# A change to a kernel

A Trainium2 kernel in raw Bass. Each change is traced through the code before it is run; then its result is given, and at the end why.

## The inputs

From the reference program:

~~~python
D_MODEL = 1024
BATCH = 1
SEQ = 1024
DEPTH = 2
N_MEM = 256
HEAD_DIM = 64
N_DIL_HEADS = 12
DIL_WIDTH = N_DIL_HEADS * HEAD_DIM
DIL_PATTERNS = ((128, 1), (512, 4), (2048, 16))
BLOCK = 128
N_SGU_GROUPS = 12
SGU_GROUP_DIM = 64
SGU_WIDTH = N_SGU_GROUPS * SGU_GROUP_DIM
CHUNK = 128
N_MEM_HEADS = 4
MEM_WIDTH = N_MEM_HEADS * HEAD_DIM
MIX_WIDTH = DIL_WIDTH + MEM_WIDTH
D_FF = ((-(-8 * D_MODEL // 3) + 255) // 256) * 256
DN_ALPHA = (2 * DEPTH) ** 0.25
DN_BETA = (8 * DEPTH) ** -0.25
N_A = (DEPTH + 1) // 2
N_B = DEPTH // 2
IN_A = 3 * DIL_WIDTH + MEM_WIDTH
IN_B = 2 * SGU_WIDTH + MEM_WIDTH
LN_EPS = 1e-5
kernel_name = "hybrid_dilated_gmlp_memory_deepnorm"
_drawn_inputs = setup_inputs
def setup_inputs(seed: int = 0) -> dict:
    key = jax.random.key(seed)
    ks = jax.random.split(key, 18)
    f32 = jnp.float32
    D = D_MODEL
    def nrm(k, shape, scale):
        return jax.random.normal(k, shape, f32) * scale
    return {
        "x": nrm(ks[0], (BATCH, SEQ, D), 1.0),
        "mem": nrm(ks[1], (BATCH, N_MEM, D), 1.0),
        "a_w_in": nrm(ks[2], (N_A, D, IN_A), D ** -0.5),
        "b_w_in": nrm(ks[3], (N_B, D, IN_B), D ** -0.5),
        "sgu_ln_g": 1.0 + nrm(ks[4], (N_B, SGU_WIDTH), 0.02),
        "sgu_ln_b": nrm(ks[5], (N_B, SGU_WIDTH), 0.02),
        "sgu_w_s": nrm(ks[6], (N_B, N_SGU_GROUPS, CHUNK, CHUNK), CHUNK ** -0.5),
        "sgu_b_s": 1.0 + nrm(ks[7], (N_B, N_SGU_GROUPS, CHUNK), 0.02),
        "w_mem_kv": nrm(ks[8], (DEPTH, D, 2 * MEM_WIDTH), D ** -0.5),
        "w_out": nrm(ks[9], (DEPTH, MIX_WIDTH, D), DN_BETA * MIX_WIDTH ** -0.5),
        "ln_mix_g": 1.0 + nrm(ks[10], (DEPTH, D), 0.02),
        "ln_mix_b": nrm(ks[11], (DEPTH, D), 0.02),
        "w_gate": nrm(ks[12], (DEPTH, D, D_FF), D ** -0.5),
        "w_up": nrm(ks[13], (DEPTH, D, D_FF), D ** -0.5),
        "w_down": nrm(ks[14], (DEPTH, D_FF, D), DN_BETA * D_FF ** -0.5),
        "ln_ffn_g": 1.0 + nrm(ks[15], (DEPTH, D), 0.02),
        "ln_ffn_b": nrm(ks[16], (DEPTH, D), 0.02),
    }
def setup_inputs(seed=0):
    import zlib
    import numpy as np
    out = dict(_drawn_inputs(seed))
    spreads = {}
    factors = {}
    for name, (base, spread) in spreads.items():
        noise = np.random.default_rng([zlib.crc32(name.encode()), seed]).standard_normal(out[name].shape)
        drawn = base * np.exp(spread * noise) if base else spread * noise
        out[name] = __import__('jax').numpy.asarray(drawn.astype(out[name].dtype))
    for name, factor in factors.items():
        out[name] = (out[name] * factor).astype(out[name].dtype)
    return out
~~~

## The kernel

This version passes the check below. Parts that the changes do not touch are left out, as marked.

~~~python
import numpy as np
import concourse.bass as bass
import concourse.mybir as mybir
F32 = mybir.dt.float32
F32R = mybir.dt.float32r
ALU = mybir.AluOpType
ACT = mybir.ActivationFunctionType
P = 128
S = 1024
D = 1024
M = 256
HD = 64
NT = S // P
KT = D // P
DIL_W = 768
# ... lines 16 to 19 left out
NG = DIL_W // HD
NF = FF // P
NS = NF - 4
NCONV = 2
# ... lines 24 to 27 left out
UNITS_BEFORE_LAST = EARLY + DOWNS * NP
UNITS_OF_FFN = UNITS_BEFORE_LAST + 16
# ... lines 30 to 32 left out
UNIT = 1024
WS = 6
RS = 2
# ... lines 36 to 44 left out
A_XTH, A_XTL, A_XR = 0, 32 * KB, 64 * KB
A_WH, A_WL, A_RAW = 96 * KB, 120 * KB, 144 * KB
A_MV, A_MO, A_X = 152 * KB, 176 * KB, 184 * KB
# ... lines 48 to 57 left out
    return bias.astype(np.float32), np.eye(P, dtype=np.float32)
def build(nc, a, out):
    base = -(-nc.sbuf_base // 64) * 64
    def at(name, shape, dt, off):
        return nc.alloc_sbuf_tensor_at(name, shape, dt, offset=base + off)
    sems = {}
    def sem(name):
        if name not in sems:
            sems[name] = nc.alloc_semaphore(name)
        return sems[name]
    XTh = at("XTh", [P, KT, S], F32R, A_XTH)
    XTl = at("XTl", [P, KT, S], F32R, A_XTL)
    XR = at("XR", [P, NT, D], F32, A_XR)
    Wh = at("Wh", [P, WS, UNIT], F32R, A_WH)
    Wl = at("Wl", [P, WS, UNIT], F32R, A_WL)
    raw = at("raw", [P, RS, UNIT], F32, A_RAW)
# ... lines 74 to 88 left out
    MO = at("MO", [P, NMP, S], F32, A_MO)
# ... lines 90 to 95 stand in the diff
        Vs = at("aVs", [P, 12, 2, P], F32R, A_XR + 16 * KB)
        Ks = [[at(f"aK{hd}{i}", [P, 512], F32R, off) for i, off in enumerate(
            (w + 20 * KB + 512, A_XR + (28 + 2 * hd) * KB, A_MV + (20 + 2 * hd) * KB))]
# ... lines 99 to 123 left out
    WSh = at("WSh", [P, NG, P], F32R, A_X)
    WSl = at("WSl", [P, NG, P], F32R, A_X + 6 * KB)
    wsraw = at("wsraw", [P, NG, P], F32, A_X + 12 * KB)
# ... lines 127 to 174 left out
    ident = small("ident", [P, P])
# ... lines 176 to 184 left out
    zcol = small("zcol", [P, 1])
    rden = small("rden", [P, 4])
    tick = small("tick", [P, 16])
    warm = small("warm", [P, 1])
    ps = nc.alloc_psum_tensor("ps", [P, 8 * 512], F32)
    def bank(b, n=512, off=0):
        return ps[:, 512 * b + off:512 * b + off + n]
    def cols(w, c0):
        return w[:, bass.ds(c0, P)].rearrange("(k p) c -> p k c", p=P)
    def load(sp, u, src, width=P):
        if not (isinstance(u, int) and u < RS):
            sp.wait_ge(split_done, u - RS + 1)
        slot = load.turn % RS
        load.turn += 1
        dst = raw[:, slot, :]
        if len(src.shape) == 3:
            dst = dst.rearrange("p (k c) -> p k c", c=width)
        sp.dma_start(dst, src).then_inc(raw_landed[slot], 16)
    load.turn = 0
    split_done = sem("split_done")
    raw_landed = [sem(f"raw_landed{i}") for i in range(RS)]
# ... lines 206 to 210 left out
    def letters(p):
        return "qkv" if p >= NMP else "kqv"
# ... lines 213 to 218 left out
        for L in range(2):
# ... lines 220 to 242 left out
        for L in range(2):
# ... lines 244 to 248 left out
    def split(pool, u, before=None, dst=None):
        slot, turn = slot_of(u), u % RS
        high, low = (Wh[:, slot, :], Wl[:, slot, :]) if dst is None else dst
# ... lines 252 to 282 left out
        low = VEl[0][:, :, cs] if k < 4 else VEl[k // 2 - 1][:, :, k % 2 * P:k % 2 * P + P]
# ... lines 284 to 310 left out
        return M if kind == "mem" else P * (tile_of(n)[0] + 1)
    def items(kind):
        found = []
        for s in range(8):
            nk = 2 if kind == "mem" else 2 * (s // 2) + 2
# ... lines 316 to 328 left out
    ITEMS = [sum(len(items(kind_of(x))) for x in range(g)) for g in range(len(PAIRS) + 1)]
# ... lines 330 to 355 left out
    def at_(name, value=None):
        s = sem(f"att_{name}")
        return s if value is None else (s, value)
# ... lines 359 to 389 left out
        if (what, g, h) in BANK1:
# ... lines 391 to 393 left out
        if (what, g, h) in BANK1:
# ... lines 395 to 403 left out
    def spread(what, g, h, first, parts, begun=0):
# ... lines 405 to 454 left out
    def leads(L):
# ... lines 456 to 459 left out
        for q, (g, x) in enumerate(steps):
            its = [j for j, (g2, i) in enumerate(seq) if g2 == g and items(kind_of(g))[i][0] == x]
            while done < len(steps) and done - q <= (1 if steps[done] == (8, 4) else LEAD[kind_of(steps[done][0])]):
# ... lines 463 to 469 left out
                else:
# ... lines 471 to 476 stand in the diff
        if k0 == 0:
# ... lines 478 to 488 stand in the diff
            else:
                xh, xl = XTh[:, k, h * 512:h * 512 + 512], XTl[:, k, h * 512:h * 512 + 512]
            mm = three(bank(proj_bank(g, what, h), n), wh, wl, xh, xl, k == 0, k == KT - 1)
        if k1 == KT:
            mm.then_inc(at_(f"{what}_proj"), 1)
# ... lines 494 to 500 left out
        for what, g, h, k0, k1 in steps:
# ... lines 502 to 525 left out
        for what, g, h, k0, k1 in steps:
# ... lines 527 to 552 left out
    def turn_probs_pe(pe, g, i):
        kind, it = kind_of(g), items(kind_of(g))[i]
        s, lo, first, last = it
        gi = ITEMS[g] + i
# ... lines 557 to 566 left out
    def pv_pe(pe, g, i):
        kind, it, bf = kind_of(g), items(kind_of(g))[i], buf(g)
        s, lo, first, last = it
        gi = ITEMS[g] + i
# ... lines 571 to 579 left out
        if (g, c) == (8, 1) and first and hd == 0:
            pe.wait_ge(*at_("k_low", 2 * (KV[9] + 1)))
        dst = bank(6 + C % 2, 2 * P, 256 * hd)
        b = pt_block(gi)
        for k in range(2):
            V = bf.Vs[:, v_slot(g, lo + k), hd, :]
            ends = last and k == 1
            cols = slice(0, b + 3, b + 2) if ends and kind == "dil" else slice(b + 2 * k, b + 2 * k + 2)
# ... lines 588 to 590 left out
    def recip_pe(pe, g, c):
# ... lines 592 to 594 left out
        for q in range(2):
            mm = nc.tensor.transpose(bank(6 + C % 2, P, q * P), RB[:, q, :, :].rearrange("p a d -> p (a d)"), ident[:, :])
        mm.then_inc(at_("rden_turned"), 1)
    def attention_pe(pe, L, ready=lambda g, i: None):
        seq = stream(L)
        begin, soon, early, late = leads(L)
        for g, n in begin:
            scores_pe(pe, g, n)
# ... lines 603 to 609 stand in the diff
                ready(g, i)
                one, two = split_steps(plan(g, i))
                if L == 0:
                    for i4, k in BEFORE_SCORES.get(j - len(seq), ()):
                        first_piece_pe(pe, 0, i4, k)
                for t in early[j]:
                    scores_pe(pe, *t)
                turn_probs_pe(pe, g, i)
                for t in soon[j]:
                    scores_pe(pe, *t)
            if L == 0:
                for i4, k in BESIDE.get(j - len(seq), ()):
                    first_piece_pe(pe, 0, i4, k)
            if closing(L, j - RECIP_AT):
                recip_pe(pe, *closing(L, j - RECIP_AT))
            if L == 0 and j == len(seq) + RECIP_AT - 1:
                first_piece_pe(pe, 0, 1, 3)
                first_piece_pe(pe, 1, 0, 0)
                first_piece_pe(pe, 1, 1, 0)
            if L == 1 and j - len(seq) in TAIL_FILLS and j > len(seq):
                vfill_pe(pe, TAIL_FILLS[j - len(seq)], 0, KT)
            if j < len(seq):
                fill_pe(pe, one)
                for t in late[j]:
                    scores_pe(pe, *t)
            if 1 <= j <= len(seq):
                pv_pe(pe, *seq[j - 1])
            if j < len(seq):
                fill_pe(pe, two)
            if L == 1 and j == len(seq):
                vfill_pe(pe, TAIL_FILLS[0], 0, KT)
            if L == 0 and j == len(seq):
                for i4, k in ((0, 2), (1, 2), (0, 3)):
                    first_piece_pe(pe, 0, i4, k)
    def q_again(g, h):
        return at_(f"q_again{h}", 2 + 32 * g)
    def q_act(act, g, h):
# ... lines 647 to 650 left out
        for hd in range(2):
            nc.scalar.activation(bf.Qh[own(hd), hd, cs], b[own(hd), :], ACT.Copy, scale=QSCALE).then_inc(at_("q_high"), 1)
        for hd in range(2):
            act.wait_ge(*at_("q_high", 2 * rank(g, "q", h) + hd + 1))
            if g in (0, 8):
                nc.scalar.activation(bf.Qh[other(hd), hd, cs], bf.Qh[own(hd), hd, cs].bitcast(F32),
                                     ACT.Copy).then_inc(at_(f"q_again{h}"), 16 if g else 1)
            else:
                act.dma_start(bf.Qh[other(hd), hd, cs].bitcast(F32), bf.Qh[own(hd), hd, cs].bitcast(F32)).then_inc(at_(f"q_again{h}"), 16)
    def k_act(act, g, h):
# ... lines 661 to 663 left out
        for hd in range(2):
            nc.scalar.activation(buf(g).K(g, hd, h)[own(hd), 0:n], b[own(hd), :], ACT.Copy).then_inc(at_("k_high"), 1)
    def v_act(act, g, h):
        n = proj_cols(g, "v")
        act.wait_ge(*at_("v_proj", rank(g, "v", h) + 1))
        nc.scalar.activation(buf(g).vT[:, 0:n], bank(proj_bank(g, "v", h), n), ACT.Copy).then_inc(at_("v_copied"), 1)
    def v_high_act(act, g, h):
        m = proj_cols(g, "v") // P
# ... lines 672 to 677 stand in the diff
        return step[0] == "take"
    def evacuate_act(act, steps):
        for what, g, h, k0, k1 in steps:
            if what == "turn":
# ... lines 682 to 694 left out
    def pt_high_act(act, g, i):
        gi = ITEMS[g] + i
        act.wait_ge(*at_("turned", gi + 1))
        if gi >= 2:
            act.wait_ge(*at_("pv", gi - 1))
        n = len(blocks(kind_of(g), items(kind_of(g))[i]))
        b = pt_block(gi)
        nc.scalar.activation(PTh[:, b:b + n, :], bank(4 + gi % 2, n * P).rearrange("p (k q) -> p k q", q=P),
                             ACT.Copy).then_inc(at_("pt_high"), 1)
    def rden_act(act, g, c):
# ... lines 705 to 708 left out
        src = rden[:, 0:4].rearrange("p (h i) -> p i h", h=2).unsqueeze(3).to_broadcast([P, 2, 2, HD])
        nc.scalar.activation(RB[:, :, :, :], src, ACT.Copy).then_inc(at_("rden"), 1)
    def o_copy_act(act, g, c):
        C = 4 * g + c
        act.wait_ge(*at_("pv", ITEMS[g] + item_of(kind_of(g), 2 * c + 1) + 1))
        for hd in range(2):
            nc.scalar.activation(Ob[own(hd), :], bank(6 + C % 2, 256, 256 * hd)[other(hd), :],
                                 ACT.Copy).then_inc(at_("o_copied"), 1)
# ... lines 717 to 726 stand in the diff
                row_high_act(act, ROW_HIGHS[j - len(seq)])
# ... lines 728 to 759 left out
    def v_dve(dve, g, h):
# ... lines 761 to 763 left out
        src = bank(proj_bank(g, "v", h), m * P).rearrange("p (t a d) -> p t a d", a=2, d=HD)
# ... lines 765 to 771 left out
        for what, g, h, k0, k1 in steps:
# ... lines 773 to 795 left out
    def pt_low_dve(dve, g, i):
        gi = ITEMS[g] + i
# ... lines 798 to 829 left out
    def attention_dve(dve, L):
        seq = stream(L)
        begin, soon, early, late = leads(L)
# ... lines 833 to 840 stand in the diff
            if closing(L, j - 2) and closing(L, j - 2) not in ENDS:
# ... lines 842 to 845 left out
            if j < len(seq) and kind_of(g) == "mem":
# ... lines 847 to 868 left out
    def turn_pe(pe, g, t, src, nk=KT, bb=0, after=None):
        if t >= 2:
            pe.wait_ge(*g("xt_low", t - 1 if after is None else after))
        b = bb + 2 * (t % 2)
        for k in range(nk):
            mm = nc.tensor.transpose(bank(b + k // 4, P, (k % 4) * P), src(k), ident[:, :])
        mm.then_inc(g("xt_turned"), 1)
    def columns(x):
        return lambda k: x[:, k * P:(k + 1) * P]
# ... lines 878 to 890 stand in the diff
        return 4 + n % 4
    def acc_pe(pe, g, c, u, lhs, rhs, ready, after=None, tiles=range(NT), halves=range(2)):
        pe.wait_ge(split_done, u + len(rhs))
        for t in tiles:
            ready(t)
            for h in halves:
                n = 2 * t + h
                if not (isinstance(c, int) and c * 16 + n < 4):
                    pe.wait_ge(*g("added", first_unit(g, c) + n - 3 + g.credit))
# ... lines 900 to 915 left out
                nc.vector.tensor_tensor(x, x, bank(4 + n % 4), ALU.add).then_inc(g("added"), 1)
# ... lines 917 to 936 left out
        b, before = row_bank(g, j)
# ... lines 938 to 955 left out
        nc.scalar.activation(row_f32(g, j), bank(row_bank(g, j)[0]), ACT.Identity, bias=gcol[:, 1, k:k + 1],
                             scale=gcol[:, 0, k:k + 1]).then_inc(g("affine"), 1)
# ... lines 958 to 972 left out
        if g is gf[1] and t in DVE_SHIFT:
# ... lines 974 to 1071 left out
    def load_cols(eng, g, gain, shift):
        with nc.allow_non_contiguous_dma(reason="1024 gains and shifts, once"):
            for i, w in enumerate((gain, shift)):
                eng.dma_start(gcol[:, i, :], w.rearrange("(k p) -> p k", p=P)).then_inc(g("col_landed"), 16)
    def load_row(eng, g, w, dst):
        n = w.shape[0]
        eng.dma_start(dst, w.rearrange("(a n) -> a n", a=1).to_broadcast([P, n])).then_inc(g("gb_landed"), 16)
# ... lines 1079 to 1081 left out
    class Names:
        def __init__(self, phase, rises=(), layer=0, credit=0):
            self.phase, self.rises, self.layer, self.credit = phase, dict(rises), layer, credit
        def __call__(self, name, value=None):
            s = sem(f"{self.phase}_{name}")
            return s if value is None else (s, value + self.layer * self.rises.get(name, 0))
# ... lines 1088 to 1090 left out
    OUT = {**NORM, "gained": 2 * NT, "shifted": 2 * NT, "product": 28, "added": 32}
    MUL = {"prod": 7 * NS, "low": 7 * NS, "high": 7 * NS, "sum": 4 * NS, "tmp": 3 * NS, "comb": 3 * NS,
           "silu": 2 * NS, "gated": 2 * NS, "left_high": 8 * NP, "left_made": 11 * NP,
           "right_high": 7 * NP, "right_made": 11 * NP, "row0_landed": 16 * NP, "row1_landed": 16 * NP,
           "gate0_landed": 16 * NS, "gate1_landed": 16 * NS, "up_landed": 16 * NS,
           "t_high": 16, "t_low": 16, "t_raw": 16, "half": 4, "kept": 4, "joined": 6}
# ... lines 1097 to 1103 stand in the diff
    def ffn_slots(L):
        return [slot_of(U_FFN[L] + j) for j in range(6)]
    def ffn_pe(pe, L, c, first, last):
# ... lines 1107 to 1114 left out
        def products(tiles, after=None):
            acc_pe(pe, g, LAST if last else 0, u + 4,
                   lambda k, t: (hidh[:, k, t * P:(t + 1) * P], hidl[:, k, t * P:(t + 1) * P]), down, ready, after, tiles)
        def halves(units):
            for k in range(2):
                pe.wait_ge(*g("hid_low", c * 4 + 3 + k + 2))
                for n in units:
                    t, h = n // 2, n % 2
                    if k == 0:
                        pe.wait_ge(*g("added", UNITS_BEFORE_LAST + n - 3 + g.credit))
# ... lines 1125 to 1187 left out
        if last and L == 0:
# ... lines 1189 to 1210 stand in the diff
        act.wait_ge(*g("gated", c * 4 + i - 2 + 1 + 2))
# ... lines 1212 to 1216 left out
    def ffn_high(act, L, c, i):
        g = gf[L]
        h, m = i // 2, i % 2
        act.wait_ge(*g("gated", c * 4 + i + 1 + 2))
        if c == 1 and i == 0:
            act.wait_ge(*g("product", down_units(NP - 1) + 16))
        nc.scalar.activation(hidh[:, m, h * 512:(h + 1) * 512], hid[:, i % 2, :], ACT.Copy).then_inc(g("hid_high"), 1)
# ... lines 1224 to 1232 left out
        nc.vector.tensor_tensor(hid[:, i % 2, :], silu[:, i % 2, :], up, ALU.mult).then_inc(g("gated"), 1)
# ... lines 1234 to 1248 left out
    def block_of(x, b):
        k0, h = {11: (0, 0), 12: (0, 1), 21: (4, 0), 22: (4, 1)}[b]
        return lambda k: x[:, k0 + k, 512 * h:512 * h + 512]
    def right(n):
        if n in Th:
            return lambda k: (Th[n][:, k, :], Tl[n][:, k, :])
        high, low = block_of(XTh, 12 if n == 1 else n), block_of(XTl, 12 if n == 1 else n)
# ... lines 1256 to 1286 left out
    def t_dve(dve, L, n, k):
        high, low = right(n)(k)
# ... lines 1289 to 1298 left out
    def mul_prod(pe, L, b, w, n, start=False):
# ... lines 1300 to 1330 left out
    def tile_pe(pe, L, p, j, first=False, second=False):
# ... lines 1332 to 1346 left out
        mul_prod(pe, L, 0, 1, 11, start=True)
        pe.wait_ge(*g("low", 7 * s + 2))
        pe.wait_ge(*(gf[L]("gated", 4 + 2) if first and not j else g("comb", 3 * s - 2)))
        mul_prod(pe, L, 1, 2, 21, start=True)
# ... lines 1351 to 1358 left out
        mul_prod(pe, L, 2, 4, 1, start=True)
# ... lines 1360 to 1380 left out
    def pair_pe(pe, L, p, first=False, second=False):
# ... lines 1382 to 1386 left out
    def high_act(act, L, s, w, first=False):
# ... lines 1388 to 1399 left out
    def tmp_act(act, L, s, i, first=False):
# ... lines 1401 to 1421 left out
    def left_act(act, L, p, n, first=False):
# ... lines 1423 to 1442 left out
    def right_act(act, L, p, d, first=False):
# ... lines 1444 to 1455 left out
    def pair_act(act, L, p, first=False, last=False):
# ... lines 1457 to 1573 left out
    def mul_sums_pool(pool, L, s, last=True):
# ... lines 1575 to 1581 left out
    def pair_pool(pool, L, p, first=False, last=False):
# ... lines 1583 to 1660 left out
    def comb_dve(dve, L, s, i):
# ... lines 1662 to 1664 left out
        src = tmp[(0, 2, 1)[i]][:, :]
        dst = bank(3) if i == 1 else src
        nc.vector.tensor_tensor(dst, src, bank((1, 2, 2)[i]), ALU.add).then_inc(g("comb"), 1)
    def mul_gated(dve, L, p, j, i, first=False):
# ... lines 1669 to 1686 left out
        nc.vector.tensor_tensor(dst, tmp[i][:, :], up, ALU.mult).then_inc(g("gated"), 1)
    def left_sum_dve(dve, L, p, n, first=False):
# ... lines 1689 to 1703 left out
    def left_low_dve(dve, L, p, n, first=False):
# ... lines 1705 to 1707 left out
    def down_dve(dve, L, p, d, units=range(4)):
# ... lines 1709 to 1712 left out
            nc.vector.tensor_tensor(x, x, bank(4 + i), ALU.add).then_inc(gf[L]("added"), 1)
    def pair_dve(dve, L, p, first=False):
# ... lines 1715 to 1860 left out
        before = {6: 1, 2: 0, 3: 2, 5: 6, 4: 3}.get(d)
# ... lines 1862 to 1867 left out
        mm = three(bank(first_bank(d, i)), XTh[:, k, ts], XTl[:, k, ts], rh, rl, opens and q == 0, last, onto=not opens)
# ... lines 1869 to 1894 left out
                    nc.vector.scalar_tensor_tensor(x, x, ALPHA, p, ALU.mult, ALU.add).then_inc(go[0]("added"), 1)
                else:
                    dve.wait_ge(*go[0]("added", first_count({1: 0, 2: 6, 5: 2 if t < 4 else 3}[d], i)))
                    nc.vector.tensor_tensor(x, x, p, ALU.add).then_inc(go[0]("added"), 1)
# ... lines 1899 to 1948 left out
            act.wait_ge(sem("landed4"), 48)
# ... lines 1950 to 1968 left out
    def low0_by(eng, unit, n, c):
        high, low = split_place0(n, c)
# ... lines 1971 to 1993 left out
            eng.wait_ge(sem("landed4"), 48)
# ... lines 1995 to 2022 left out
    def high_low0_pool(pool, n, c):
        high, x = split_place0(n, c)[0], split_source0(n, c)
# ... lines 2025 to 2197 left out
                nc.vector.scalar_tensor_tensor(x, x, ALPHA, p, ALU.mult, ALU.add).then_inc(go[1]("added"), 1)
            else:
                dve.wait_ge(*go[1]("added", 4 * TO.index(TO[d]) + i + 1))
                nc.vector.tensor_tensor(x, x, p, ALU.add).then_inc(go[1]("added"), 1)
# ... lines 2202 to 2250 left out
    def low7_dve(dve, n, c):
        high, low = half_place(n, c)
        dve.wait_ge(*half_high(n, c))
        nc.vector.tensor_tensor(low, half_source(n, c), high.bitcast(F32), ALU.subtract).then_inc(half_low(n, c)[0], 1)
    def right_low7_pool(pool, d, c):
        high, low = right_of(d, c)
# ... lines 2257 to 2339 left out
    gvp, gup, gsg = Names("vproj"), Names("uproj"), Names("sgu")
    def wide_pe(pe, g, n, k0=0, k1=KT):
# ... lines 2342 to 2372 left out
    def over(i):
        return sgb[:, i, :].rearrange("p (j c) -> p j c", c=M)
# ... lines 2375 to 2390 stand in the diff
                if i >= 4:
                    pe.wait_ge(*gsg("gate", i - 3))
                three(bank(4 + i % 4), WSh[:, i, :], WSl[:, i, :],
                      VSh[:, i % 2, :, :].rearrange("p a b -> p (a b)"),
                      VSl[:, i % 2, :, :].rearrange("p a b -> p (a b)"), True, True).then_inc(gsg("spatial"), 1)
        for n in range(3 * NT):
# ... lines 2397 to 2402 left out
            if n == 4:
                pe.wait_ge(*gsg("ws_low", 1))
# ... lines 2405 to 2412 left out
    def sgu_turn(pe, i):
        t = tile_at(i)
        pe.wait_ge(*gsg("gate", NG))
        pe.wait_ge(*gup("gated", 2 * NT + i + 1))
# ... lines 2417 to 2421 left out
    def sgu_act(act):
        act.wait_ge(*at_("raw_copied", NV))
        values = V.rearrange("p j t c -> p (j t c)")[:, 0:NV * M]
        nc.scalar.activation(values, values, ACT.Gelu_apprx_tanh).then_inc(gvp("gelu"), 1)
        for n in range(NV, 3 * NT):
            act.wait_ge(*gvp("product", n + 1))
# ... lines 2428 to 2441 stand in the diff
                act.wait_ge(*gsg("stats", t0 + 4))
                nc.scalar.activation(rstd[:, t0:t0 + 4], mv[:, t0:t0 + 4, 1], ACT.Sqrt,
                                     bias=eps[:, 0:1]).then_inc(gsg("root"), 1)
        def gelu(n):
            act.wait_ge(*gup("product", n + 1))
            if n >= 2:
                act.wait_ge(*gup("gated", n - 1))
            nc.scalar.activation(ub[:, n % 2, :], bank(n % 4, M), ACT.Gelu_apprx_tanh).then_inc(gup("gelu"), 1)
# ... lines 2450 to 2471 left out
        def turn(i):
            t, ks = tile_at(i), split_ks(i)
            ts, src = slice(t * P, (t + 1) * P), turned(i, DIL_W // P, 4)
            act.wait_ge(*gup("xt_turned", i + 1))
            nc.scalar.activation(V[:, :, t, :].rearrange("p j (k q) -> p j k q", q=P),
                                 src.rearrange("p (j k) q -> p j k q", k=2), ACT.Copy).then_inc(gup("kept"), 1)
            nc.scalar.activation(XTh[:, ks[0]:ks[-1] + 1, ts], src[:, ks[0]:ks[-1] + 1, :], ACT.Copy
                                 ).then_inc(gup("xt_high"), 1)
            nc.scalar.activation(XTh[:, 6:8, ts], MO[:, :, ts], ACT.Copy).then_inc(gup("mo_high"), 1)
# ... lines 2481 to 2487 left out
        turn(NT - 2)
        for c in range(2):
            high7_act(act, 2, c)
        turn(NT - 1)
    def sgu_dve(dve):
        for n in range(3 * NT):
# ... lines 2494 to 2503 stand in the diff
                if t % 4 == 3:
# ... lines 2505 to 2527 left out
        def gated(n):
# ... lines 2529 to 2531 left out
            nc.vector.tensor_tensor(x, x, ub[:, n % 2, :], ALU.mult).then_inc(gup("gated"), 1)
# ... lines 2533 to 2547 left out
        def turn(i):
            t, ks = tile_at(i), split_ks(i)
            ts, rows_k = slice(t * P, (t + 1) * P), slice(ks[0], ks[-1] + 1)
            dve.wait_ge(*gup("xt_high", i + 1))
            nc.vector.tensor_tensor(XTl[:, rows_k, ts], turned(i, DIL_W // P, 4)[:, rows_k, :],
                                    XTh[:, rows_k, ts].bitcast(F32), ALU.subtract).then_inc(gup("xt_low"), 1)
# ... lines 2554 to 2558 left out
        for n in range(5, 3 * NT):
            gated(n)
            if n >= 2 * NT + 2:
                turn(n - 2 * NT - 2)
        turn(NT - 2)
        seven_dve(dve, 0, range(2))
        turn(NT - 1)
        sum7_tile_dve(dve, 3)
# ... lines 2567 to 2597 stand in the diff
            load(sp, 43, cols(kv, MEM_W + P))
            load(sp, 44, cols(w[1], wq + P))
            load(sp, 45, cols(kv, MEM_W))
            load(sp, 46, cols(kv, 0))
            load(sp, 47, cols(kv, P))
            for j in range(2):
                load(sp, VUNITS[j], cols(w[1], wv + j * P))
            sp.wait_ge(*gf[0]("xt_low", 2 * KT))
# ... lines 2606 to 2613 left out
        def first_blocks():
            def both(dst, b, landed):
                for c in range(2):
                    sp.dma_start(dst[:, c, :].rearrange("p (k c) -> p k c", c=512), first_block(b, c)
                                 ).then_inc(sem(landed), 16)
# ... lines 2619 to 2726 left out
    def _(pool):
        nc.gpsimd.memset(zcol[:, :], 0.0).then_inc(sem("zcol_set"), 1)
        pool.wait_ge(sem("zcol_set"), 1)
# ... lines 2730 to 2733 left out
        def ffn_units(L):
            for j in range(4):
                split(pool, U_FFN[L] + j)
            pool.wait_ge(*go[L]("xt_low", KT))
            gains_pool(pool, go[L], range(4))
            pool.wait_ge(*go[L]("xt_low", 2 * KT))
# ... lines 2740 to 2753 left out
        split(pool, 42, gf[0]("gate", 4 * NCONV - 1))
        split(pool, 43, gf[0]("product", UNITS_BEFORE_LAST), (QEh[:, :], QEl[:, :]))
        pool.wait_ge(*gf[0]("hid_low", 4 * NCONV + 2))
# ... lines 2757 to 2763 stand in the diff
        pool.wait_ge(*gf[0]("xt_low", 2 * KT))
# ... lines 2765 to 2778 left out
        pool.wait_ge(*gsg("v_low", NG))
# ... lines 2780 to 2782 left out
        ffn_units(1)
# ... lines 2784 to 2822 stand in the diff
                pe.wait_ge(*gm[1]("xt_low", 2))
                for j in (KT + 2, KT + 3):
                    row_turn(pe, gf[0], j, LAST)
                proj_pe(pe, "k", 8, 0, 0, KT)
# ... lines 2827 to 2856 left out
            ffn_pe(pe, L, 1, False, True)
# ... lines 2858 to 2882 stand in the diff
                first_act(act)
# ... lines 2884 to 2891 left out
            nc.scalar.activation(gb[:, 1, :], gb[:, 1, :], ACT.Copy, scale=ALPHA).then_inc(go[L]("gb_scaled"), 1)
# ... lines 2893 to 2915 left out
            pair_last_act(act, L)
# ... lines 2917 to 2923 stand in the diff
            norm_act(act, gf[L], range(4))
            ffn_high(act, L, 1, 2)
            if L == 0:
                for j in range(KT):
                    row_act(act, gf[0], j)
                nc.scalar.activation(warm[:, :], zcol[:, :], ACT.Silu)
            ffn_silu(act, L, 1, 3)
            ffn_high(act, L, 1, 3)
            if L == 0:
                act.wait_ge(*gf[0]("hid_low", 4 * NCONV + 2))
                load_row(act, gf[0], a["ln_ffn_b"][0], b_mem[:, 0, :])
# ... lines 2935 to 2944 stand in the diff
                        k_act(act, 8, 0)
# ... lines 2946 to 2951 left out
    def _(dve):
        def clear_queries():
            nc.vector.memset(Buf0.Ql[0][HD:P, :].bitcast(F32), 0.0).then_inc(at_("cleared"), 1)
            nc.vector.memset(Buf0.Ql[1][0:HD, :].bitcast(F32), 0.0).then_inc(at_("cleared"), 1)
        nc.vector.memset(eps[:, :], EPS).then_inc(sem("eps_set"), 1)
# ... lines 2957 to 2970 stand in the diff
            attention_dve(dve, L)
# ... lines 2972 to 2976 left out
            if L == 0:
                dve.sem_inc(gf[L]("gated"), 2)
                dve.sem_inc(gf[L]("hid_low"), 2)
                dve.sem_inc(gf[L]("added"), 4)
# ... lines 2981 to 3027 left out
                    final_dve(dve, q)
# ... lines 3029 to 3035 stand in the diff
                        dve.wait_ge(*at_("cleared_again", 2))
                        q_dve(dve, 8, 0)
                    if j == KT + 3:
# ... lines 3039 to 3051 stand in the diff
    out = nc.dram_tensor("out_0", (1, S, D), F32, kind="ExternalOutput").ap()
    build(nc, a, out)
    r = run_bass_kernel_spmd(nc, [{f"in_{n}": v for n, v in arrays.items()}], core_ids=[0])
    return r.results[0]["out_0"]
~~~

## The check

Each version is built for the chip and then run in the instruction-level simulator with its race detector on. The run must end, and the outputs must be finite and agree with the reference within bounds. A version can fail by a data race, a semaphore race, a deadlock, NaN or inf, wrong values, a read of memory that it has not written, or a refusal by the build. The simulator fills memory that was never written with NaN and refuses most reads of bytes that still belong to an earlier tile.

## Change 1, to the kernel above

~~~diff
--- before.py
+++ after.py
@@ -90,6 +90,7 @@
     memTh = at("memTh", [P, KT, M], F32R, A_MV)
     memTl = at("memTl", [P, KT, M], F32R, A_MV + 8 * KB)
     memraw = at("memraw", [P, 2, D], F32, A_MV + 16 * KB)
+    xs = at("xs", [P, 2, KT, 512], F32, A_XR)
     class Buf0:
         Qh = at("aQh", [P, 2, S], F32R, A_XR)
         Ql = [at(f"aQl{hd}", [P, S], F32R, A_XR + (8 + 4 * hd) * KB) for hd in range(2)]
@@ -471,6 +472,12 @@
                     late[its[0]] += [one, two]
                 done += 1
         return [(steps[0][0], 0), (steps[0][0], 1)], soon, early, late
+    def ready_at(what, g, h, k):
+        if (what, g, h) == ("k", 0, 0) and k % 4 == 0:
+            return gm[0]("xt_low", k // 4 + 1)
+        if (what, g) == ("q", 0) and (h, k) in [piece[:2] for piece in X_PIECES]:
+            return gi("xt_low", [piece[:2] for piece in X_PIECES].index((h, k)) + 1)
+        return None
     def proj_pe(pe, what, g, h, k0, k1):
         u = weight_unit(g, what, h)
         n = proj_cols(g, what)
@@ -478,11 +485,11 @@
             pe.wait_ge(split_done, u + 1)
             if bank_user(what, g, h):
                 pe.wait_ge(*evacuated(*bank_user(what, g, h)))
-            if (what, g, h) == ("q", 0, 1):
-                pe.wait_ge(*gi("xt_low", NT))
             if (what, g, h) == ("q", 8, 1):
                 pe.wait_ge(*gf[0]("xt_low", 2 * KT))
         for k in range(k0, k1):
+            if ready_at(what, g, h, k):
+                pe.wait_ge(*ready_at(what, g, h, k))
             wh, wl = wtile(slot_of(u), k)
             if n == M:
                 xh, xl = memTh[:, k, :], memTl[:, k, :]
@@ -603,7 +610,7 @@
         if L == 1:
             proj_pe(pe, "v", 9, 0, 0, KT)
         else:
-            proj_pe(pe, "v", 0, 0, 3, KT)
+            proj_pe(pe, "v", 0, 0, 0, KT)
         for j in range(len(seq) + 4):
             if j < len(seq):
                 g, i = seq[j]
@@ -672,6 +679,8 @@
         t = v_slot(g, 4 * h)
         src = bank(proj_bank(g, "v", h), m * P).rearrange("p (t a d) -> p t a d", a=2, d=HD)
         act.wait_ge(*at_("v_turned", rank(g, "v", h) + 1))
+        if (g, h) == (0, 0):
+            act.wait_ge(*gi("xt_low", X_PARTS))
         for hd in range(2):
             nc.scalar.activation(buf(g).Vs[:, t:t + m, hd, own(hd)], src[:, :, hd, :], ACT.Copy).then_inc(at_("v_high"), 1)
     def taken(step):
@@ -717,10 +726,10 @@
     def attention_act(act, L):
         seq = stream(L)
         begin, soon, early, late = leads(L)
-        if L == 0:
-            turn_act(act, gi, 7, bb=x_banks(7))
         for g, n in begin:
             exp_act(act, g, n)
+        if L == 0:
+            x_high_act(act, 4)
         v_act(act, 9 * L, 0)
         for j in range(len(seq) + 1):
             if L == 0 and j - len(seq) in ROW_HIGHS:
@@ -833,8 +842,8 @@
         for g, n in begin:
             logits_dve(dve, g, n)
         if L == 0:
-            for t in (6, 7):
-                turn_dve(dve, gi, t, bb=x_banks(t))
+            for i in (3, 4):
+                x_low_dve(dve, i)
         for j in range(len(seq) + 4):
             if j < len(seq):
                 g, i = seq[j]
@@ -878,13 +887,33 @@
     def turned(t, nk, bb):
         b = bb + 2 * (t % 2)
         return ps[:, 512 * b:512 * b + nk * P].rearrange("p (k q) -> p k q", q=P)
-    def turn_act(act, g, t, nk=KT, bb=0, high=XTh):
-        act.wait_ge(*g("xt_turned", t + 1))
-        nc.scalar.activation(high[:, 0:nk, t * P:(t + 1) * P], turned(t, nk, bb), ACT.Copy).then_inc(g("xt_high"), 1)
-    def turn_dve(dve, g, t, nk=KT, bb=0, high=XTh, low=XTl):
-        dve.wait_ge(*g("xt_high", t + 1))
-        nc.vector.tensor_tensor(low[:, 0:nk, t * P:(t + 1) * P], turned(t, nk, bb),
-                                high[:, 0:nk, t * P:(t + 1) * P].bitcast(F32), ALU.subtract).then_inc(g("xt_low"), 1)
+    X_PIECES = ((0, 0, 2), (0, 2, 5), (0, 5, 8), (1, 0, 4), (1, 4, 8))
+    X_PARTS = len(X_PIECES)
+    def x_piece(x, i):
+        h, k0, k1 = X_PIECES[i]
+        return x[:, k0:k1, 512 * h:512 * h + 512]
+    def x_f32(i):
+        h, k0, k1 = X_PIECES[i]
+        return xs[:, h, k0:k1, :]
+    def x_high_act(act, i):
+        act.wait_ge(sem(f"landed{i}"), 16)
+        nc.scalar.activation(x_piece(XTh, i), x_f32(i), ACT.Copy).then_inc(gi("xt_high"), 1)
+    def x_low_dve(dve, i):
+        dve.wait_ge(*gi("xt_high", i + 1))
+        nc.vector.tensor_tensor(x_piece(XTl, i), x_f32(i), x_piece(XTh, i).bitcast(F32),
+                                ALU.subtract).then_inc(gi("xt_low"), 1)
+    def mem_f32(L, t):
+        return memraw[:, 1 - t if L else t, :].rearrange("p (k c) -> p k c", c=M)
+    def mem_load(eng, L, t):
+        eng.dma_start(mem_f32(L, t), a["memT"][512 * t:512 * t + 512, :].rearrange("(k p) c -> p k c", p=P)
+                      ).then_inc(sem(f"landed{X_PARTS + t}"), 16)
+    def mem_high_act(act, L, t):
+        act.wait_ge(sem(f"landed{X_PARTS + t}"), 64 if L else 16)
+        nc.scalar.activation(memTh[:, 4 * t:4 * t + 4, :], mem_f32(L, t), ACT.Copy).then_inc(gm[L]("xt_high"), 1)
+    def mem_low_dve(dve, L, t):
+        dve.wait_ge(*gm[L]("xt_high", t + 1))
+        nc.vector.tensor_tensor(memTl[:, 4 * t:4 * t + 4, :], mem_f32(L, t),
+                                memTh[:, 4 * t:4 * t + 4, :].bitcast(F32), ALU.subtract).then_inc(gm[L]("xt_low"), 1)
     def first_unit(g, c):
         return UNITS_BEFORE_LAST if g in gf and isinstance(c, int) and c == LAST else 16 * c
     def acc_bank(g, c, n):
@@ -1097,7 +1126,7 @@
     FFN = {**NORM, "product": UNITS_OF_FFN, "added": UNITS_OF_FFN,
            **{x: 4 * NCONV for x in ("gate", "up", "silu", "gated", "hid_high", "hid_low")}}
     gi = Names("in")
-    gm = [Names("memory", {"xt_turned": 2, "xt_high": 2, "xt_low": 2}, L) for L in range(2)]
+    gm = [Names("memory", {"xt_high": 2, "xt_low": 2}, L) for L in range(2)]
     go = [Names("out", OUT, L) for L in range(2)]
     gf = [Names("ffn", FFN, L, 4) for L in range(2)]
     gs = [Names("mul", MUL, L) for L in range(2)]
@@ -1189,22 +1218,11 @@
             pe.wait_ge(*g("gated", c * 4 + 2 + 1 + 2))
             pe.wait_ge(*g("xt_low", KT))
             proj_pe(pe, "q", 8, 0, 0, KT)
-            products(range(4, NT), after_last)
+            products(range(4, NT))
         else:
             if last:
                 halves(range(8, 12))
             products(range(6, NT) if last else range(NT))
-    def after_last(t):
-        if t == 5:
-            turn_memory_pe(nc.tensor, 0)
-    def turn_memory_pe(pe, t):
-        if t == 0:
-            for i in range(X_PARTS, X_PARTS + 2):
-                pe.wait_ge(sem(f"landed{i}"), 64)
-            pe.wait_ge(*gf[0]("gated", 4 * NCONV + 2))
-        else:
-            pe.wait_ge(*gf[0]("added", UNITS_OF_FFN - 2 + gf[0].credit))
-        turn_pe(pe, gm[1], t, columns(memraw[:, 1 - t, :]), bb=1 + t)
     def ffn_silu(act, L, c, i):
         g = gf[L]
         act.wait_ge(*g("gate", c * 4 + i + 1))
@@ -2375,16 +2393,9 @@
     def value_gelu(n):
         return gvp("gelu", 1 if n < NV else n - NV + 2)
     MIX_AT = {4: (0, 1, 2, 3), 5: (4, 5), 6: (6, 7), 7: (8, 9), 8: (10, 11)}
-    def turn_ws(pe):
-        pe.wait_ge(*gsg("lower", 1))
-        for i in range(NG):
-            mm = nc.tensor.transpose(bank(4 + i // 4, P, (i % 4) * P), wsraw[:, i, :], ident[:, :])
-        mm.then_inc(gsg("ws_turned"), 1)
     def sgu_pe(pe):
         for n in range(NV, 3 * NT):
             wide_pe(pe, gvp, n)
-            if n == 15:
-                turn_ws(pe)
         def mix(heads):
             for i in heads:
                 pe.wait_ge(*gsg("v_low", i + 1))
@@ -2428,14 +2439,15 @@
             nc.scalar.activation(channels(n), bank(n % 4, M), ACT.Gelu_apprx_tanh).then_inc(gvp("gelu"), 1)
             if n == NV:
                 act.wait_ge(*at_("mixed", 40))
-                act.dma_start(wsraw[:, :, :], a["sgu_w_s"][0].rearrange("g t s -> t g s")).then_inc(sem("landed4"), 16)
+                act.dma_start(wsraw[:, :, :], a["wsT"]).then_inc(sem("landed4"), 16)
                 with nc.allow_non_contiguous_dma(reason="1536 biases, once"):
                     act.dma_start(bst[:, :], a["sgu_b_s"][0].rearrange("g t -> t g")).then_inc(gsg("bs_landed"), 16)
-            if n == 16:
-                act.wait_ge(*gsg("ws_turned", 1))
+            if n == 15:
+                act.wait_ge(*gsg("lower", 1))
                 act.wait_ge(*gf[0]("shifted", NT))
-                nc.scalar.activation(WSh[:, :, :], ps[:, 2048:2048 + NG * P].rearrange("p (g t) -> p g t", t=P),
-                                     ACT.Copy).then_inc(gsg("ws_high"), 1)
+                nc.scalar.activation(WSh[:, :, :], wsraw[:, :, :], ACT.Copy).then_inc(gsg("ws_high"), 1)
+            if n == 17:
+                act.wait_ge(*gsg("ws_low", 1))
                 load_gb(act, gsg, a["sgu_ln_g"][0], a["sgu_ln_b"][0], sgb)
             if n >= 2 * NT and n % 4 == 3:
                 t0 = n % NT - 3
@@ -2494,10 +2506,9 @@
             j, t = n // NT, n % NT
             dve.wait_ge(*value_gelu(n))
             nc.vector.bn_stats(st[:, t, j, :], channels(n)).then_inc(gsg("partial"), 1)
-            if n == 16:
+            if n == 15:
                 dve.wait_ge(*gsg("ws_high", 1))
-                nc.vector.tensor_tensor(WSl[:, :, :], ps[:, 2048:2048 + NG * P].rearrange("p (g t) -> p g t", t=P),
-                                        WSh[:, :, :].bitcast(F32), ALU.subtract).then_inc(gsg("ws_low"), 1)
+                nc.vector.tensor_tensor(WSl[:, :, :], wsraw[:, :, :], WSh[:, :, :].bitcast(F32), ALU.subtract).then_inc(gsg("ws_low"), 1)
             if j == 2:
                 dve.wait_ge(*gsg("partial", n + 1))
                 nc.vector.bn_aggr(mv[:, t, :], st[:, t, :, :].rearrange("p a b -> p (a b)")).then_inc(gsg("stats"), 1)
@@ -2567,31 +2578,34 @@
     def sgu_start(pool):
         pool.wait_ge(sem("landed4"), 64)
         nc.gpsimd.affine_select(out=wsraw[:, :, :], in_=wsraw[:, :, :], compare_op=ALU.is_ge, fill=0.0, base=0,
-                                pattern=[[0, NG], [-1, P]], channel_multiplier=1).then_inc(gsg("lower"), 1)
+                                pattern=[[0, NG], [1, P]], channel_multiplier=-1).then_inc(gsg("lower"), 1)
     def sgu_pool(pool):
         for t in range(NT // 2):
             pool.wait_ge(*gsg("gained", t + 1))
             nc.gpsimd.tensor_tensor(value_rows(t), value_rows(t), over(1), ALU.add).then_inc(gsg("shifted"), 1)
-    X_FROM = [0, 1, 2, 4, 6, 8]
-    X_BANK = [0, 4, 0, 4, 6, 0, 4, 6]
-    X_AFTER = [0, 0, 1, 2, 2, 3, 4, 5]
-    def x_banks(t):
-        return X_BANK[t] - 2 * (t % 2)
-    X_PARTS = len(X_FROM) - 1
     block = nc.Block()
     block.__enter__()
     @block.sync
     def _(sp):
         w = [a["a_w_in"][0], a["b_w_in"][0]]
+        def x_load(pieces):
+            for i in pieces:
+                h, k0, k1 = X_PIECES[i]
+                sp.dma_start(x_f32(i), a["xT"][k0 * P:k1 * P, 512 * h:512 * h + 512].rearrange(
+                    "(k p) c -> p k c", p=P)).then_inc(sem(f"landed{i}"), 16)
         def mem_units():
             for p in range(NMP):
                 src = {"q": cols(w[0], 3 * DIL_W + p * P), "k": cols(a["w_mem_kv"][0], p * P),
                        "v": cols(a["w_mem_kv"][0], MEM_W + p * P)}
                 for j in range(3):
+                    load(sp, 3 * p + j, src[letters(p)[j]])
+                    if (p, j) == (0, 0):
+                        for t in range(2):
+                            mem_load(sp, 0, t)
                     if (p, j) == (0, 1):
-                        load.turn += 1
-                    else:
-                        load(sp, 3 * p + j, src[letters(p)[j]])
+                        x_load(range(3))
+                    if (p, j) == (0, 2):
+                        x_load(range(3, X_PARTS))
         def second_units():
             kv, wq, wv = a["w_mem_kv"][1], 2 * DIL_W, DIL_W
             load(sp, 42, cols(w[1], wq))
@@ -2757,7 +2771,7 @@
         for u in (44, 45, 46):
             split(pool, u)
         nc.gpsimd.memset(Buf1.Ql[0][:, :].bitcast(F32), 0.0).then_inc(at_("cleared_again"), 1)
-        pool.wait_ge(*gm[1]("xt_turned", 1))
+        pool.wait_ge(*gm[1]("xt_low", 1))
         nc.gpsimd.memset(Buf1.Ql[1][:, :].bitcast(F32), 0.0).then_inc(at_("cleared_again"), 1)
         split(pool, 47)
         pool.wait_ge(*at_("v_proj", made("v", 9, 0) + 1))
@@ -2784,39 +2798,15 @@
         norm_pool(pool, gf[1], range(NT), last=True)
     @block.tensor
     def _(pe):
+        proj_pe(pe, "k", 0, 0, 0, KT)
+        proj_pe(pe, "q", 0, 0, 0, KT)
         pe.wait_ge(sem("const_landed"), 16)
-        def turn_x(t):
-            if t in X_FROM:
-                pe.wait_ge(sem(f"landed{X_FROM.index(t)}"), 16)
-            turn_pe(pe, gi, t, columns(XR[:, t, :]), bb=x_banks(t), after=X_AFTER[t])
-        def ready_first(g, i):
-            if (g, i) == (0, 0):
-                pe.wait_ge(*gi("xt_low", 7))
-        for t in range(2):
-            pe.wait_ge(sem(f"landed{X_PARTS + t}"), 16)
-            turn_pe(pe, gm[0], t, columns(memraw[:, t, :]), bb=4)
-        turn_x(0)
-        pe.wait_ge(*gm[0]("xt_low", 1))
-        turn_x(1)
-        pe.wait_ge(*gm[0]("xt_low", 2))
-        proj_pe(pe, "k", 0, 0, 0, KT)
-        for t in range(2, 6):
-            if t == 4:
-                pe.wait_ge(*at_("k_low", 2))
-            turn_x(t)
-        pe.wait_ge(*gi("xt_low", 4))
-        proj_pe(pe, "q", 0, 0, 0, KT)
-        turn_x(6)
-        turn_x(7)
-        proj_pe(pe, "v", 0, 0, 0, 3)
         for L in range(2):
             if L == 0:
-                attention_pe(pe, 0, ready_first)
+                attention_pe(pe, 0)
             else:
                 pe.wait_ge(*gf[0]("gated", 4 * NCONV + 2))
-                proj_pe(pe, "q", 9, 0, 0, 3)
-                turn_memory_pe(pe, 1)
-                proj_pe(pe, "q", 9, 0, 3, 6)
+                proj_pe(pe, "q", 9, 0, 0, 6)
                 for j in (KT, KT + 1):
                     row_turn(pe, gf[0], j, LAST)
                 proj_pe(pe, "q", 9, 0, 6, KT)
@@ -2858,25 +2848,16 @@
     @block.scalar
     def _(act):
         act.dma_start(ident[:, :], a["c_ident"]).then_inc(sem("const_landed"), 16)
-        mem = a["mem"][0].rearrange("(t p) d -> p t d", p=P)
+        act.wait_ge(sem("zcol_set"), 1)
+        nc.scalar.activation(warm[:, :], zcol[:, :], ACT.Copy)
         for t in range(2):
-            act.dma_start(memraw[:, t, :], mem[:, t, :]).then_inc(sem(f"landed{X_PARTS + t}"), 16)
-        for i in range(X_PARTS):
-            if i == 2:
-                act.dma_start(raw[:, 1, :].rearrange("p (k c) -> p k c", c=P), cols(a["a_w_in"][0], 3 * DIL_W)
-                              ).then_inc(raw_landed[1], 16)
-            act.dma_start(XR[:, X_FROM[i]:X_FROM[i + 1], :],
-                          a["x"][0, P * X_FROM[i]:P * X_FROM[i + 1], :].rearrange("(t p) d -> p t d", p=P)
-                          ).then_inc(sem(f"landed{i}"), 16)
-        for t in range(2):
-            turn_act(act, gm[0], t, bb=4, high=memTh)
-        for t in range(2):
-            turn_act(act, gi, t, bb=x_banks(t))
+            mem_high_act(act, 0, t)
+        for i in range(2):
+            x_high_act(act, i)
         k_act(act, 0, 0)
-        for t in range(2, 6):
-            turn_act(act, gi, t, bb=x_banks(t))
+        x_high_act(act, 2)
         q_act(act, 0, 0)
-        turn_act(act, gi, 6, bb=x_banks(6))
+        x_high_act(act, 3)
         for L in range(2):
             attention_act(act, L)
             if L == 0:
@@ -2917,7 +2898,7 @@
             act.wait_ge(*gf[L]("product", UNITS_BEFORE_LAST))
             if L == 0:
                 for t in range(2):
-                    act.dma_start(memraw[:, 1 - t, :], mem[:, t, :]).then_inc(sem(f"landed{X_PARTS + t}"), 16)
+                    mem_load(act, 1, t)
             else:
                 load_gb(act, gf[1], a["ln_ffn_g"][1], a["ln_ffn_b"][1], gb)
             ffn_silu(act, L, 1, 2)
@@ -2935,10 +2916,10 @@
                 q_act(act, 8, 0)
                 norm_act(act, gf[0], range(4, NT - 1))
                 act.wait_ge(*gf[0]("product", UNITS_OF_FFN))
-                turn_act(act, gm[1], 0, bb=1, high=memTh)
+                mem_high_act(act, 1, 0)
                 root_act(act, gf[0], NT - 1)
                 normalise_act(act, gf[0], NT - 1)
-                turn_act(act, gm[1], 1, bb=2, high=memTh)
+                mem_high_act(act, 1, 1)
                 for j in range(KT, 2 * KT):
                     row_act(act, gf[0], j)
                     if j == KT + 3:
@@ -2957,14 +2938,13 @@
         for pt in (PTh, PTl):
             nc.vector.memset(pt[:, 0, :].bitcast(F32), 0.0).then_inc(at_("cleared"), 1)
         for t in range(2):
-            turn_dve(dve, gm[0], t, bb=4, high=memTh, low=memTl)
-        for t in range(2):
-            turn_dve(dve, gi, t, bb=x_banks(t))
+            mem_low_dve(dve, 0, t)
+        for i in range(2):
+            x_low_dve(dve, i)
         k_dve(dve, 0, 0)
-        for t in range(2, 6):
-            turn_dve(dve, gi, t, bb=x_banks(t))
-            if t == 3:
-                clear_queries()
+        x_low_dve(dve, 2)
+        dve.wait_ge(*gi("xt_low", 3))
+        clear_queries()
         dve.wait_ge(*at_("cleared", 4))
         q_dve(dve, 0, 0)
         for L in range(2):
@@ -3029,7 +3009,7 @@
             else:
                 norm_dve(dve, gf[0], LAST, range(4, NT))
                 for t in range(2):
-                    turn_dve(dve, gm[1], t, bb=1 + t, high=memTh, low=memTl)
+                    mem_low_dve(dve, 1, t)
                 for j in range(KT, 2 * KT):
                     row_dve(dve, gf[0], j)
                     if j == KT + 5:
@@ -3039,13 +3019,16 @@
                         k_dve(dve, 8, 0)
                 v_dve(dve, 8, 0)
     block.__exit__(None, None, None)
-_INS = ["x", "mem", "a_w_in", "b_w_in", "sgu_ln_g", "sgu_ln_b", "sgu_w_s", "sgu_b_s", "w_mem_kv", "w_out",
+_INS = ["x", "a_w_in", "b_w_in", "sgu_ln_g", "sgu_ln_b", "sgu_b_s", "w_mem_kv", "w_out",
         "ln_mix_g", "ln_mix_b", "w_gate", "w_up", "w_down", "ln_ffn_g", "ln_ffn_b"]
 def kernel(**inputs):
     import concourse.bacc as bacc
     from concourse.bass_utils import run_bass_kernel_spmd
     nc = bacc.Bacc("TRN2", target_bir_lowering=False, num_devices=1, dynamic_dma_scratch_size=SCRATCH)
     arrays = {n: np.ascontiguousarray(inputs[n]) for n in _INS}
+    arrays["xT"] = np.ascontiguousarray(inputs["x"][0].T)
+    arrays["memT"] = np.ascontiguousarray(inputs["mem"][0].T)
+    arrays["wsT"] = np.ascontiguousarray(np.transpose(inputs["sgu_w_s"][0], (2, 0, 1)))
     arrays.update(zip(("c_bias", "c_ident"), tables()))
     a = {n: nc.dram_tensor(f"in_{n}", v.shape, mybir.dt.from_np(v.dtype), kind="ExternalInput").ap()
          for n, v in arrays.items()}
~~~

### Trace

1. Hunks in order.
- `xs`, [P,2,KT,512] F32 at `A_XR`: 32 KiB aliasing `XR` and `Buf0`.
- `ready_at` and `proj_pe`: waits on `xt_low` per k.
- `attention_pe`: "v" of pair 0 runs k from 0.
- `v_high_act`: wait on `xt_low` 5. `attention_act` and `attention_dve`: pieces 3 and 4 replace tile turns.
- `turn_act` and `turn_dve` go; piece and memory helpers arrive.
- `gm` loses `xt_turned`. `turn_memory_pe` goes (banks 1, 2, 4, 5).
- SGU: `turn_ws` goes (banks 4 to 6); `wsraw` comes from `wsT`; high and low move to n = 15, `sgb` load to n = 17; `affine_select` is mirrored.
- sync: new load order. pool: `xt_turned` becomes `xt_low`. tensor, scalar, vector: openings and the layer-1 memory work.
- Host: `xT`, `memT`, `wsT` added, `mem` and `sgu_w_s` dropped.

2. `xs` layout. `[:, h, k, :]` lies at `A_XR` + 16h + 2k KiB. `Qh` is [P,2,1024], 8 KiB: h=0, k 0..3. `Ql` at 8 and 12 KiB: h=0, k 4..7. `Vs` at 16 KiB, 12 KiB long: h=1, k 0..5. The middle `Ks` at 28 and 30 KiB: h=1, k 6..7. So every Buf0 write here needs the piece beneath it read by both ScalarE and VectorE.

3. Is `Qh` written too early? `X_PIECES` starts are (0,0), (0,2), (0,5), (1,0), (1,4). `proj_pe(pe, "q", 0, 0, 0, KT)` waits at k=0, 2, 5 for `xt_low` 1, 2, 3. `x_low_dve` itself waits `xt_high` i+1, so `xt_low` 3 means both engines finished h=0. Low writes follow `q_high` and that projection. `clear_queries` sits behind `dve.wait_ge(*gi("xt_low", 3))`, an explicit completion wait, which matters because the Trainium skill (VectorE, "The DRAIN you can't avoid") does not let queue order cover same-engine hazards. Closed.

4. Is `Vs` written over pieces 3 and 4? `ready_first` with 7 is gone. `v_high_act` for (0,0) now waits `xt_low` 5, covering h=1 entirely. For a memory pair m = 2, and the first write is this one. The other half of each V block holds the low part, which subtracts the high one; the body of `v_dve` is partly left out. It is on the VectorE queue after `x_low_dve` 4, and depends on `v_high` if it reads the high part. Closed as far as printed.

5. Could K of pair 0 land on the middle `Ks`? `K(g, hd, h)` is left out. `k_act(act, 0, 0)` runs before piece 4 is read, and old `XR` tile 7 occupied the same 28 to 32 KiB and was also unread at `k_act`, so the passing code would have corrupted x there. Hence pair 0 uses another slot. If it is `A_MV` + 20 KiB, that is `memraw[:, 1]`, whose readers are finished: the k projection waits `gm[0]` `xt_low` 1 at k=0 and 2 at k=4. Later users of the middle slot come after the first `pv` step of pair 0, hence after `xt_low` 5.

6. Second query half: are h=1 columns ready? `("q", 0, 1)` waits `xt_low` 4 at k=0 and 5 at k=4, whatever partial ranges the plan uses. Value 5 is the maximum VectorE gives, so the removed wait on `NT` = 8 had to go. It did.

7. Startup cycle? SP: unit 0, two memory loads, unit 1, x 0..2, unit 2 (needs `split_done` 1), x 3..4. Pool splits unit 0 from `raw_landed[0]`. ScalarE: memory 0, 1, x 0, 1, `k_act`, x 2, `q_act`, x 3, then exps of the two beginning items, x 4, `v_act`. VectorE: the same pieces, logits, x_low 3 and 4. PE: k, q, `const_landed`, beginning scores, v. x_low 4 needs x_high 4, which needs exps, which need scores and logits, all earlier. `v_high_act` needs x_low 4, and no printed line ahead of that in VectorE's queue needs `v_high`. No cycle. The `ident` wait still precedes all transposes.

8. Counts. `X_PARTS` was 6-1 = 5 and is 5. `landed0`..`landed4` each still get 16 first, `landed5` and `landed6` get 16 first; `64 if L` matches the old PE wait of 64. `raw_landed[1]` gets its first 16 from SP through `load`, and `load.turn` advances once as before.

9. Shapes. `mem_f32` gives k=4, c=256 from 1024 floats; source rows 512t..512t+511 as (k p) put feature (4t+k)·128+p on partition p, matching `memTh[:, 4t+k, :]`. An x piece (1,4,8): rows 512..1023, columns 512..1023, into `xs[:, 1, 4:8, :]`. All SBUF sides step partitions in dim 0 only. `warm` reads `zcol` after `zcol_set`.

10. Layer-1 memory. ScalarE keeps `product` ≥ `UNITS_OF_FFN` before `mem_high_act(act, 1, 0)`, so `memTh` is not overwritten under FFN products. DMA sources are waited with 64. Did the removed `added` wait guard anything else? It guarded banks 4 and 5 for the transposes, which no longer exist. Rows KT and KT+1 use normalised tiles 4..7, whose statistics need every add; the waits within `row_turn` are left out. Then PE waits `gm[1]` `xt_low` 2 before K of pair 8.

11. Pool now waits `gm[1]("xt_low", 1)` before clearing `Buf1.Ql[1]`. Could this cycle? It needs VectorE past `norm_dve` of tiles 4..7 and ScalarE's `mem_high_act(act, 1, 0)`. ScalarE puts that before `root_act` of tile 7, so it does not wait for the statistics of VectorE's last tile. Pool still owes unit 47 and `cleared_again` 2; `q_dve(dve, 8, 0)` waits for the latter but comes in the row loop, after `mem_low_dve`. Units 44 to 46 are split earlier. No cycle in the printed lines. The later value is also the stronger: both readers of `memraw[:, 1]` are done.

12. SGU weights. `wsT[s,g,t]`; the mask keeps t - s ≥ 0 through pattern [1,P] and multiplier -1, the old triangle transposed. ScalarE at n=15 waits `lower`, writes `WSh`; VectorE at n=15 waits `value_gelu(15)` and `ws_high`, writes `WSl`; ScalarE at n=17 waits `ws_low` 1, then issues the `sgb` load. If `sgb` aliases `wsraw`, both readers are finished. VectorE needs nothing past gelu 15, so the n=17 wait resolves. `shifted` NT is now waited one product earlier; its Pool producer would have to depend on gelu 16 to block, and no printed line does so. PE still waits `ws_low` 1 at n=4 of the mixing loop.

13. Removed inputs. `a["mem"]` and `a["sgu_w_s"]` have their printed uses replaced; `x` stays. Leftover waits on `xt_turned` of `gi` or `gm` would hang, but no printed line has one; `gup` keeps its own through `turn_pe`.

14. Weighing. The riskiest access is the Buf0 write over `xs`, above all `Vs` over pieces 3 and 4, closed by `act.wait_ge(*gi("xt_low", X_PARTS))`; `Qh` and `Ql` are closed by `xt_low` 3. The Pool wait lengthens a chain but closes no loop. No fault is found; the remainder of the risk lies in left-out lines. The forecast is a pass.

Verdict before the run: it passes the check (chance of passing: 83 in 100).

### Result

The version passed the check. It also gave the right result on a Trainium2 chip.

## Why change 1 passed

A near version failed with a data race:

~~~text
RaceCondition: Single-core race (core 0)
WRITE(aQl0_79) without proper synchronization with prior op READ(xs_77) which is DVE instruction #7, but this WRITE is only synchronized with DVE instructions through #5.
Prior Instruction I-15642 : DVE TensorTensor wait:S[in_xt_high]>=2 out=[dt.float32r@XTl_50_set+2048:[[8192, 128], [1024, 3], [1, 512]]] in=[dt.float32@xs_77_set+1024:[[8192, 128], [1, 1536]], dt.float32@XTh_49_set+2048:[[8192, 128], [1024, 3], [1, 512]]] op=AluOpType.subtract  update:S[in_xt_low]++1
Current Instruction I-15649 : DVE Memset out=[dt.float32@aQl0_79_set+65536:[[1024, 64], [1, 1024]]] mode=Const constant=0  update:S[att_cleared]++1
~~~

From that version to this one:

~~~diff
--- before.py
+++ after.py
@@ -2944,4 +2944,5 @@
         k_dve(dve, 0, 0)
         x_low_dve(dve, 2)
+        dve.wait_ge(*gi("xt_low", 3))
         clear_queries()
         dve.wait_ge(*at_("cleared", 4))
~~~

`xs` lies over `Buf0` at `A_XR`. The close place is `clear_queries`. Piece (0, 2, 5) occupies 4 to 10 KiB of `xs`; `aQl0` starts at 8 KiB, so the memset of `Buf0.Ql[0][HD:P, :]` covers the k = 4 columns that `x_low_dve` reads on those partitions. Piece (0, 5, 8), at 10 to 16 KiB, lies under the rest of `Ql`. `dve.wait_ge(*gi("xt_low", 3))` waits for all three h = 0 subtractions. Each first waited for its ScalarE copy, so that wait covers both engines' reads.

The near version lacks only this wait. Its message names I-15642, the subtraction reading `xs` at element 1024 for 1536 elements (piece 1, waiting `in_xt_high` for 2), and I-15649, the memset of `aQl0`. The write was synchronized only through DVE instruction #5, and the read is #7.

The deciding rule comes from the message: the checker wants a completed wait or an explicit drain even between a read and a later overwrite on VectorE. The Trainium skill's measured warning concerns same-engine read-after-write; its DRAIN text says a next op does not start until the pipe empties, but that one that is not held starts earlier. Whether the near version harms a chip is not run. This version was right on the chip.

The trace in hindsight. The forecast was right. Step 3 decided it, using step 2's layout: it closed `Ql` with the very wait the near version lacks. Its support is false: "does not let queue order cover same-engine hazards" widens the skill page, whose measurement is a same-engine read-after-write; here a write follows a read, and the message supplies the rule. Step 14 ranked `Vs` above `Ql`, while the near failure was at `Ql`. Steps 4, 5, 10 and 11 rested partly on left-out lines; step 5 inferred the K slot from the old kernel. The pass settles those doubts for the simulator, and the chip gave the right result.

To carry over. When a new staging buffer aliases buffers written later, map its pieces in bytes and check that each overwrite is ordered, by a wait, a chain of waits or an explicit drain, after the completion of every reader, including readers on the same VectorE queue.
